# A change to a kernel

A Trainium2 kernel in raw Bass. Each change is traced through the code before it is run; then its result is given, and at the end why.

## The inputs

From the reference program:

~~~python
D_MODEL = 1024
BATCH = 1
SEQ = 512
DEPTH = 1
MIX_WIDTH = D_MODEL
MOBA_WIDTH = MIX_WIDTH // 2
MOBA_HEAD_DIM = 64
MOBA_HEADS = MOBA_WIDTH // MOBA_HEAD_DIM
MOBA_BLOCK = 256
MOBA_TOPK = 3
QUERY_CHUNK = 128
GDN_WIDTH = MIX_WIDTH - MOBA_WIDTH
GDN_HEAD_DIM = 128
GDN_HEADS = GDN_WIDTH // GDN_HEAD_DIM
GDN_CONV = 4
GDN_CHUNK = 64
IN_SPLITS = (MOBA_WIDTH,) * 4 + (GDN_WIDTH,) * 4 + (GDN_HEADS, GDN_HEADS)
IN_WIDTH = sum(IN_SPLITS)
RMS_EPS = 1e-6
NEG_INF = -1e30
A_HEADS = 4
A_DK = 128
A_DV = 128
A_CHUNK = 64
A_QK_W = A_HEADS * A_DK
A_V_W = A_HEADS * A_DV
B_HEADS = 8
B_KV_GROUPS = 2
B_HPG = B_HEADS // B_KV_GROUPS
B_HEAD_DIM = 64
B_Q_W = B_HEADS * B_HEAD_DIM
B_KV_W = B_KV_GROUPS * B_HEAD_DIM
CMP_LEN = 32
CMP_STRIDE = 16
CMP_HIDDEN = 256
SEL_LEN = 64
SEL_TOPK = 16
WINDOW = 512
Q_BLOCK = 128
FORCE_SCORE = 1e4
NEG = -1e30
ROPE_THETA = 500000.0
ROT_DIM = B_HEAD_DIM // 4
D_FF = 4 * D_MODEL
EPS = 1e-6
N_IN = int(sum(IN_SIZES))
def setup_inputs(seed=0):
    out = dict(first_inputs(seed))
    for name, value in second_inputs(seed + 1).items():
        if name != "x":
            out[name + "_2"] = value
    return out
def setup_inputs(seed=0):
    import zlib
    import numpy as np
    out = dict(_drawn_inputs(seed))
    spreads = {}
    factors = {'norm1_g_2': 5.4,
     'lb_param_2': 2.814,
     'hgrn_norm_g_2': 8.0,
     'cmp_pe_k_2': 8.0,
     'cmp_pe_v_2': 38.128,
     'cmp_w1_k_2': 2.87,
     'cmp_w2_k_2': 2.875,
     'norm2_g_2': 14.184,
     'final_g_2': 7.791}
    for name, (base, spread) in spreads.items():
        noise = np.random.default_rng([zlib.crc32(name.encode()), seed]).standard_normal(out[name].shape)
        drawn = base * np.exp(spread * noise) if base else spread * noise
        out[name] = __import__('jax').numpy.asarray(drawn.astype(out[name].dtype))
    for name, factor in factors.items():
        out[name] = (out[name] * factor).astype(out[name].dtype)
    return out
~~~

## The kernel

This version passes the check below. Parts that the changes do not touch are left out, as marked.

~~~python
from contextlib import ExitStack
import numpy as np
import concourse.bass as bass
from concourse import mybir
F32 = mybir.dt.float32
F32R = mybir.dt.float32r
I32 = mybir.dt.int32
ALU = mybir.AluOpType
ACT = mybir.ActivationFunctionType
AX = mybir.AxisListType.X
P = 128
T = 512
NT = T // P
D = 1024
KD = D // P
NC = 512
EPS = 1e-6
BIG = 1e30
H1, DH = 8, 64
HG, DG = 4, 128
N_CMP, CMP_C = 31, 32
# ... lines 22 to 25 left out
UPS = 4
# ... lines 27 to 31 left out
GATE_SLABS = 4
# ... lines 33 to 36 left out
U_DZ = U_D1 + UPS * D1_SLABS
# ... lines 38 to 42 left out
U_GATE = U_Q2 + UPS * Q2_SLABS
U_BR = U_GATE + UPS * GATE_SLABS
# ... lines 45 to 47 left out
SLAB_DZ = SLAB_D1 + D1_SLABS
# ... lines 49 to 51 left out
SLAB_AI = SLAB_B2 + B2_SLABS
SLAB_Q2 = SLAB_AI + 1
SLAB_GATE = SLAB_Q2 + Q2_SLABS
SLAB_BR = SLAB_GATE + GATE_SLABS
# ... lines 56 to 63 left out
    at, out = 0, {}
# ... lines 65 to 113 left out
def two_blocks(nc, units, consts, params, x, w_ba, norm_post, final_g, positions, pe_kv, w1_kv, w2_kv, out):
# ... lines 115 to 117 left out
    def sb(name, shape, dtype, at):
        return nc.alloc_sbuf_tensor_at(name, shape, dtype, offset=base + int(at * KB))
    with ctx:
# ... lines 121 to 124 left out
        SMALL = sb("small", [P, 384], F32, 14.5)
# ... lines 126 to 128 left out
        X = sb("residual", [P, NT, D], F32, 48)
        ht_hi = sb("ht_hi", [P, KD, T], F32R, 64)
        ht_lo = sb("ht_lo", [P, KD, T], F32R, 80)
        def const(name):
            a, b = CONST_COLS[name]
            return C[:, a:b]
        def param(name, k=0, n=1):
            a = PARAM_COLS[name][0] + k
            return PAR[:, a:a + n]
        ident = const("ident")
        PB = sb("feature_major", [P, 20, T], F32, 96)
# ... lines 140 to 161 left out
        acc = [nc.alloc_psum_tensor(f"acc{b}", [P, NC], F32) for b in range(4)]
        aux = [nc.alloc_psum_tensor(f"aux{b}", [P, NC], F32) for b in range(4)]
# ... lines 164 to 172 left out
        acc_out = [sem(f"acc_out{b}") for b in range(4)]
# ... lines 174 to 176 left out
        flip_lo = sem("flip_lo")
        stored = sem("stored")
        class Steps:
            def __init__(self, eng, semaphore):
                self.eng, self.sem, self.at, self.made = eng, semaphore, 0, 0
            def __call__(self, instruction):
                self.at = self.at + 1
# ... lines 184 to 193 stand in the diff
                self.at = start + count * per
        def alone(eng):
            eng.sem_inc(wait_passed, 1)
# ... lines 197 to 201 left out
        def weight_piece(pe, unit, j, b, k0, hi, lo, slab, first, last, tokens_out):
# ... lines 203 to 222 left out
        def weight_slab(pe, unit, hi, lo, slab, tokens_out, units=UPS, operand=None, in_turn=False):
            together = units - 2 if in_turn else units
            order = [(j, b) for j in range(together) for b in range(4)]
            order += [(j, b) for b in range(4) for j in range(together, units)]
            for j, b in order:
# ... lines 228 to 239 stand in the diff
            if b < 3:
                eng.wait_ge(acc_ready[b], slab + 1)
            else:
                eng.wait_ge(unit_used, last_unit + 1)
        def flip_on_tensor(pe, source, chunks, count, tiles_ready):
            for k in range(chunks):
                n = count + k
                if n >= 4:
                    pe.wait_ge(flip_lo, n - 3)
                    pe.wait_ge(flip_hi, n - 3)
                for t in range(NT):
                    if k == 0 and tiles_ready is not None:
                        pe.wait_ge(tiles_ready, t + 1)
                    done = nc.tensor.transpose(aux[k % 4][:, t * P:(t + 1) * P], source(t, k), ident)
                done.then_inc(flipped, 1)
# ... lines 255 to 258 left out
        def flip_lo_part(eng, hi, lo, chunks, count, weight):
            for k in range(chunks):
                eng.wait_ge(flip_hi, count + k + 1)
                nc.vector.scalar_tensor_tensor(out=lo[:, k], in0=aux[k % 4][:], scalar=weight(k),
                                               in1=hi[:, k].bitcast(F32), op0=ALU.mult,
                                               op1=ALU.subtract).then_inc(flip_lo, 1)
        FLIP1, FLIP_MIXED = 0, KD
        FLIP2 = FLIP_MIXED + KD
        FLIP_A, FLIP_B = FLIP2 + KD, FLIP2 + KD + 4
        FLIP3 = FLIP_B + 4
        def rsqrt(step, v, y, t):
            step(nc.vector.tensor_scalar(y.bitcast(I32), v.bitcast(I32), -0.5, float(0x5f3759df),
                                         ALU.mult, ALU.add))
            for _ in range(3):
                step(nc.vector.scalar_tensor_tensor(out=t, in0=y, scalar=-0.5, in1=y,
                                                    op0=ALU.mult, op1=ALU.mult))
                step(nc.vector.tensor_tensor(t, t, v, ALU.mult))
                step(nc.vector.scalar_tensor_tensor(out=y, in0=t, scalar=1.5, in1=y,
                                                    op0=ALU.add, op1=ALU.mult))
        def small(a, n):
            return SMALL[:, a:a + n]
# ... lines 280 to 284 left out
        go_ss, go_rs, t32, nega = small(272, 16), small(288, 16), small(304, 32), small(336, 4)
# ... lines 286 to 293 left out
        values_used = sem("values_used")
        STEPS = H1 * NT
        MOBA, SELECTED, WINDOW = 0, STEPS, 2 * STEPS
        class Banks:
            def __init__(self, scores, flips, values, q_st, pr, pt):
                self.scores, self.flips, self.values = scores, flips, values
# ... lines 300 to 307 stand in the diff
                        return
                    pair, (h, t) = n // 8, divmod(n % 8, NT)
                    if n % 8 == 0:
                        pe.wait_ge(q_staged, i * 2 + (first // 8 + pair + 1))
                    if n >= B.ring:
                        pe.wait_ge(biased, i * BODY + (first + n - B.ring + 1))
# ... lines 314 to 337 left out
                for n in range(BODY):
                    scores(n + B.ring - 1)
                    fill(1)
                    flip(n)
# ... lines 342 to 349 stand in the diff
                    nc.scalar.activation(B.pt[:, n % 2, :w], B.flips[n % len(B.flips)][:, :w],
                                         ACT.Copy).then_inc(probs_out, 1)
                for n in range(BODY + B.lag):
                    if n < BODY:
                        w = (n % NT + 1) * P
                        act.wait_ge(biased, i * BODY + (first + n + 1))
                        nc.scalar.activation(B.pr[:, n % B.ring, :w], B.pr[:, n % B.ring, :w], ACT.Exp,
                                             scale=-1.0, bias=nmin[:, n:n + 1],
                                             accum_out=psum_[:, n:n + 1]).then_inc(probs, 1)
                    if n >= B.lag:
                        move(n - B.lag)
                after_body(i)
# ... lines 362 to 403 left out
        on = {n: sem(n) for n in names}
# ... lines 405 to 410 left out
        def spread(column, n):
            return column.unsqueeze(2).to_broadcast([P, HG, n])
# ... lines 413 to 415 left out
        PB2 = sb("feature_major_2", [P, 16, T], F32, 96)
        PA2 = sb("token_major_2", [P, 3, NT, NC], F32, 128)
        VH, AG, VSW = PA2[:, 0], PA2[:, 1], PA2[:, 2]
        YB = sb("y_b", [P, NT, NC], F32, 152)
        OA = sb("hgrn_out", [P, NT, HG, DG], F32, 152)
        hn = ("F", "LF", "KK", "B", "E", "EI", "ET", "QD", "KD", "KL", "QL", "KTM", "AM", "SS", "SQ")
# ... lines 422 to 431 stand in the diff
        hid4 = sb("cmp_hidden_4", [P, 2, 2, 4, CMP_C], F32, 130)
        hid = sb("cmp_hidden", [P, 2, 2, 2, CMP_C], F32, 132)
        pe = sb("cmp_positions", [P, 2, 16], F32, 133)
# ... lines 435 to 464 stand in the diff
        w1_in = [sem(f"w1_in{j}") for j in range(2)]
        w1_used = sem("w1_used")
# ... lines 467 to 475 stand in the diff
            done.then_inc(on["h_ktflip"], 1)
# ... lines 477 to 491 left out
            for t in range(NT):
# ... lines 493 to 495 left out
                if t:
# ... lines 497 to 502 stand in the diff
            with pe.Fori(0, B2_SLABS) as i:
                weight_slab(pe, i * UPS + U_B2, ht_hi, ht_lo, i + SLAB_B2, False, operand=(flip_lo, FLIP2))
            weight_slab(pe, U_AI, ht_hi, ht_lo, SLAB_AI, True)
            for b in range(4):
                pe.wait_ge(acc_out[b], SLAB_Q2)
# ... lines 508 to 578 stand in the diff
            flip_on_tensor(pe, lambda t, k: xn[:, t, k * P:(k + 1) * P], KD, FLIP3, on["normalized3"])
            with pe.Fori(0, FF_HALVES) as f:
                with pe.Fori(0, FF1_SLABS) as i:
                    weight_slab(pe, f * U_HALF + i * UPS + U_FF, ht_hi, ht_lo, f * SLABS_HALF + i + SLAB_FF, False,
                                operand=(flip_lo, FLIP3))
# ... lines 584 to 603 left out
        def act_second(act):
# ... lines 605 to 620 left out
            nc.scalar.activation(c1, c1, ACT.Tanh, scale=0.5).then_inc(on["lb_tanh"], 1)
            for by_token in (False, True):
                with act.Fori(2 * by_token, 2 * by_token + 2) as h:
                    hgrn_head_on_scalar(act, h)
                    for b in range(4):
                        wait_bank(act, b, h + SLAB_Q2, h * UPS + (U_Q2 + UPS - 1))
                        target = PA2[:, h + -1, b] if by_token else PB2[:, h * 4 + (8 + b)]
# ... lines 628 to 647 stand in the diff
                        act.wait_ge(w1_used, ab + 1)
                        act.dma_start(w1[:, ab].rearrange("p a b -> p (a b)"), w1_kv[1, ab])\
# ... lines 650 to 683 stand in the diff
                nc.scalar.activation(xn[:, t], X[:, t], ACT.Square,
                                     accum_out=ss[:, t:t + 1]).then_inc(on["x3_squares"], 1)
            flip_hi_part(act, ht_hi, KD, FLIP3, lambda k: param("norm2", k))
            with act.Fori(0, FF_HALVES) as f:
                with act.Fori(0, FF1_SLABS) as i:
                    for b in range(4):
                        act.wait_ge(on["fflo_s"], f * 16 + i * 4 + 1)
# ... lines 691 to 702 left out
        def dve_second(eng, step):
# ... lines 704 to 733 left out
            V.tensor_tensor(c1, param("lb", 0, 4), param("lb", 4, 4), ALU.subtract).then_inc(on["lb_in"], 1)
# ... lines 735 to 737 left out
            step(V.tensor_scalar(c1, c1, -0.5, 0.5, ALU.mult, ALU.add))
# ... lines 739 to 745 stand in the diff
                                ALU.add).then_inc(on["h_f"], 1)
                eng.wait_ge(on["h_lf"], h + 1)
                step(V.tensor_scalar(HB["KK"][:], HB["F"][:], -1.0, 1.0, ALU.mult, ALU.add))
                V.tensor_tensor_scan(HB["B"][:], const("restart"), HB["LF"][:], 0.0, ALU.mult,
                                     ALU.add).then_inc(on["h_b"], 1)
# ... lines 751 to 787 left out
                                       op1=ALU.add).then_inc(on["h_states"], 1)
# ... lines 789 to 821 stand in the diff
                tokens = kc2[:, kv].rearrange("p g (c l two) -> p l (g c) two", l=8, two=2)[:, :, :, 0]
                for ab in range(2):
                    done = V.tensor_tensor(
                        xc[:, kv, ab].rearrange("p l g c -> p l (g c)"), tokens,
                        pe[:, kv, 8 * ab:8 * ab + 8].unsqueeze(2).to_broadcast([P, 8, 2 * CMP_C]), ALU.add)
# ... lines 827 to 866 stand in the diff
                attention_on_vector(
                    eng, first, branch_banks, step, lambda i, pair: PB2[:, i * 2 + (8 + pair)],
                    lambda h: const("causal"),
# ... lines 870 to 892 stand in the diff
                for b in range(4):
                    wait_bank(eng, b, slab, last_unit)
                    cols = X[:, b, bass.ts(n, NC)]
                    V.tensor_tensor(cols, cols, acc[b][:], ALU.add).then_inc(acc_out[b], 1)
# ... lines 897 to 904 left out
                        V.tensor_tensor(ff_s[:, b], ff_r[:, b], ff_r[:, b], ALU.mult).then_inc(on["square_s"], 1)
# ... lines 906 to 916 left out
            for t in range(NT):
                V.scalar_tensor_tensor(out=xn[:, t], in0=X[:, t], scalar=rstd[:, t:t + 1], in1=fin_w[:],
                                       op0=ALU.mult, op1=ALU.mult).then_inc(on["final_s"], 1)
        def sp_rest(sp):
            rows = out.rearrange("(t p) d -> p t d", p=P)
            for t in range(NT):
# ... lines 923 to 930 stand in the diff
            sp.dma_start(X[:], x.rearrange("(t p) d -> p t d", p=P)).then_inc(x_in, 16)
            sp.dma_start(C[:], consts).then_inc(consts_in, 16)
            sp.dma_start(PAR[:], params).then_inc(consts_in, 16)
            for j in range(RING):
                sp.dma_start(raw[:, j].rearrange("p k n -> p (k n)"), units[j]).then_inc(raw_in[j], 16)
# ... lines 936 to 945 left out
            def split(unit, i, j, reused):
                pool.wait_ge(raw_in[j], i * 16 + 16)
                if reused:
                    pool.wait_ge(unit_used, unit - (PARTS - 1))
                    alone(pool)
                slot = j % PARTS
                nc.gpsimd.tensor_tensor(w_hi[:, slot], raw[:, j], one, ALU.mult).then_inc(hi_split, 1)
                pool.wait_ge(hi_split, unit + 1)
                nc.gpsimd.tensor_tensor(w_lo[:, slot], raw[:, j], w_hi[:, slot].bitcast(F32),
                                        ALU.subtract).then_inc(w_split, 1)
# ... lines 956 to 1076 left out
        def _(act):
# ... lines 1078 to 1137 left out
            for n in range(O1_SLABS):
                for b in range(4):
                    wait_bank(act, b, n + SLAB_O1, n * UPS + (U_O1 + UPS - 1))
                    nc.scalar.activation(xn[:, b, n * NC:(n + 1) * NC], acc[b][:], ACT.Square,
                                         accum_out=half_ss[:, 4 * n + b:4 * n + b + 1])\
                        .then_inc(on["mixed_squares"], 1)
            act_second(act)
# ... lines 1145 to 1151 stand in the diff
                step(V.tensor_scalar(ss, ss, 1.0 / width, EPS, ALU.mult, ALU.add))
                rsqrt(step, ss, rstd, tmp4)
# ... lines 1154 to 1198 left out
                V.tensor_reduce(sums[:, n // 4, :, n % 4], sq[:], AX, ALU.add).then_inc(on["g_reduced"], 1)
# ... lines 1200 to 1303 left out
def kernel(**inputs):
# ... lines 1305 to 1307 left out
    w, w2 = a["w_in"][0], a["w_in_2"][0]
    q2 = w2[:, 2048:2560].reshape(D, 2, 4, DH).transpose(0, 2, 1, 3).reshape(D, NC)
    kv = w2[:, 2560:3328]
    gate = w2[:, 3352:5400]
    at = lambda m, *starts: [m[:, c:c + NC] for c in starts]
# ... lines 1313 to 1323 stand in the diff
        slabs += [a["w_ff1_2"][0][:, half][:, i * NC:(i + 1) * NC] for i in range(FF1_SLABS)]
        slabs += [a["w_ff2_2"][0][half, n:n + NC] for n in (0, NC)]
# ... lines 1326 to 1362 left out
~~~

## The check

Each version is built for the chip and then run in the instruction-level simulator with its race detector on. The run must end, and the outputs must be finite and agree with the reference within bounds. A version can fail by a data race, a semaphore race, a deadlock, NaN or inf, wrong values, a read of memory that it has not written, or a refusal by the build. The simulator fills memory that was never written with NaN and refuses most reads of bytes that still belong to an earlier tile.

## Change 1, to the kernel above

~~~diff
--- before.py
+++ after.py
@@ -184,10 +184,10 @@
                 self.made += 1
                 instruction.then_inc(self.sem, 1)
                 self.eng.wait_ge(self.sem, self.at)
-            def loop(self, count, per):
+            def loop(self, count, per, first=0):
                 start = self.at
-                with self.eng.Fori(0, count) as i:
-                    self.at = i * per + start
+                with self.eng.Fori(first, first + count) as i:
+                    self.at = i * per + (start - first * per)
                     before = self.made
                     yield i
                     assert self.made - before == per, (self.made - before, per)
@@ -228,12 +228,12 @@
                 if operand is not None and b == 0:
                     pe.wait_ge(operand[0], operand[1] + (2 * j + 2))
                 weight_piece(pe, unit + j, j, b, 2 * j, hi, lo, slab, j == 0, j == units - 1, tokens_out)
-        def slab_in_pieces(pe, unit, hi, lo, slab, tokens_out):
+        def slab_in_pieces(pe, unit, hi, lo, slab, tokens_out, units=UPS):
             at = [0]
             def fill(n):
-                for p in range(at[0], min(at[0] + n, 4 * UPS)):
+                for p in range(at[0], min(at[0] + n, 4 * units)):
                     j, b = divmod(p, 4)
-                    weight_piece(pe, unit + j, j, b, 2 * j, hi, lo, slab, j == 0, j == UPS - 1, tokens_out)
+                    weight_piece(pe, unit + j, j, b, 2 * j, hi, lo, slab, j == 0, j == units - 1, tokens_out)
                 at[0] += n
             return fill
         def wait_bank(eng, b, slab, last_unit):
@@ -300,8 +300,8 @@
                 self.q_st, self.pr, self.pt, self.ring = q_st, pr, pt, len(scores)
                 self.lag = max(1, self.ring - 2)
         BODY = 2 * 8
-        def attention_on_tensor(pe, first, B, keys, values, filler):
-            with pe.Fori(0, 2) as i:
+        def attention_on_tensor(pe, first, B, keys, values, filler, bodies=(0, 2)):
+            with pe.Fori(*bodies) as i:
                 fill = filler(i)
                 def scores(n):
                     if n >= BODY:
@@ -342,8 +342,8 @@
                     if n:
                         weigh(n - 1)
                 weigh(BODY - 1)
-        def attention_on_scalar(act, first, B, after_body):
-            with act.Fori(0, 2) as i:
+        def attention_on_scalar(act, first, B, after_body, bodies=(0, 2)):
+            with act.Fori(*bodies) as i:
                 def move(n):
                     w = (n % NT + 1) * P
                     act.wait_ge(probs_flipped, i * BODY + (first + n + 1))
@@ -422,10 +422,10 @@
         HB = {n: sb(f"hgrn_{n}", [P, T], F32, 160 + 2 * i) for i, n in enumerate(hn)}
         HB["KT"] = HB["F"]
         rope = sb("rope_tables", [P, 2, T], F32, 190)
-        rope_t = sb("rope_temp", [P, 4, T], F32, 194)
+        rope_t = sb("rope_temp", [P, 2, T], F32, 194)
         pos = sb("positions_sb", [P, T], I32, 202)
         kz2 = sb("k_padded_2", [P, 2, 2, T], F32, 160)
-        kc2 = sb("cmp_tokens", [P, 2, 2, T], F32, 168)
+        kc2 = sb("cmp_tokens", [P, 2, 2, T], F32, 198)
         xc = sb("cmp_blocks", [P, 2, 2, 8, 2, CMP_C], F32, 176)
         w1 = sb("cmp_w1", [P, 2, 8, 256], F32, 96)
         w2 = sb("cmp_w2", [P, 2, 2, P], F32, 128)
@@ -435,30 +435,29 @@
         kcz = sb("cmp_keys", [P, 2, CMP_C], F32, 133.25)
         sg = sb("branch_gates", [P, NT, N_GATE], F32, 133.5)
         vcz = sb("cmp_values", [P, 2, 4, DH], F32, 134)
-        lc = sb("cmp_logits", [P, 8, CMP_C], F32, 184)
-        pc = sb("cmp_probs", [P, 8, CMP_C], F32, 185)
-        pct = sb("cmp_probs_t", [P, 2, P], F32, 186)
+        lc = sb("cmp_logits", [P, NT, 8, CMP_C], F32, 184)
+        pc = sb("cmp_probs", [P, NT, 8, CMP_C], F32, 188)
+        pct = sb("cmp_probs_t", [P, NT, 2, P], F32, 192)
         q_st2 = sb("q_staged_2", [P, 2, T], F32, 168)
         pr2 = sb("probs_2", [P, 2, T], F32, 172)
         pt2 = sb("probs_t_2", [P, 2, T], F32, 176)
         branch_banks = Banks([aux[0], aux[1]], [aux[2]], [aux[3]], q_st2, pr2, pt2)
         gate_a = sb("gate_tanh_a", [P, 8, T], F32, 96)
-        gate_b = sb("gate_tanh_b", [P, 8, T], F32, 184)
-        ya_hi, ya_lo = sb("ya_hi", [P, 4, T], F32R, 160), sb("ya_lo", [P, 4, T], F32R, 168)
-        yb_hi, yb_lo = sb("yb_hi", [P, 4, T], F32R, 112), sb("yb_lo", [P, 4, T], F32R, 120)
-        MM = sb("merged", [P, 4, T], F32, 176)
+        gate_b = sb("gate_tanh_b", [P, 8, T], F32, 180)
+        ya_hi, ya_lo = sb("ya_hi", [P, 4, T], F32R, 120), sb("ya_lo", [P, 4, T], F32R, 196)
+        yb_hi, yb_lo = sb("yb_hi", [P, 4, T], F32R, 112), sb("yb_lo", [P, 4, T], F32R, 160)
         mt_hi, mt_lo = sb("mt_hi", [P, KD, T], F32R, 128), sb("mt_lo", [P, KD, T], F32R, 144)
-        TM = sb("merged_b", [P, 2, T], F32, 200)
+        TM = sb("merged_b", [P, 2, T], F32, 168)
         ff_hi, ff_lo = sb("ff_hi", [P, 16, T], F32R, 96), sb("ff_lo", [P, 16, T], F32R, 128)
         ff_r, ff_s = sb("ff_relu", [P, 4, T], F32, 176), sb("ff_square", [P, 4, T], F32, 184)
         fin_w = sb("final_sb", [P, D], F32, 192)
         c1, c2, dec, h_ss, h_rs = small(16, 4), small(20, 4), small(24, 4), small(32, 16), small(48, 16)
-        mn8, sm8 = small(64, 8), small(72, 8)
+        mn16, sm16 = small(64, 16), small(80, 16)
         names2 = ("x2_squares normalized2 lb_in lb_tanh gate_th h_th h_f h_lf h_b h_exps h_tail h_et "
                  "h_kl h_ktflip h_ktm h_attn h_kv h_states h_o h_oa h_summed rot_ready rot_used roped "
                  "cmp_moved cmp_blocks hid_out hid4_ready cmp_kv cmp_z c_scores c_shift c_exp c_probs "
-                 "c_flip c_flip_out c_values c_out gates_in sine m_merged mt_hi_s mt_lo_s x3_squares "
-                 "normalized3 square_s ffhi_s fflo_s x4_squares final_s trig_in rope_done g_silu ").split()
+                 "c_flip c_flip_out c_values c_out sine m_merged mt_hi_s mt_lo_s x3_squares "
+                 "normalized3 square_s ffhi_s fflo_s x4_squares final_s trig_in g_silu kz_ready hid_zero ").split()
         for n in names2:
             on[n] = sem(n)
         pos_in, fin_in, pe_in, w2_in = sem("pos_in"), sem("fin_in"), sem("pe_in"), sem("w2_in")
@@ -467,9 +466,14 @@
         CHUNKS = HG_CHUNK
         def chunked(buf):
             return buf[:].rearrange("p (t c s) -> p t c s", c=2, s=CHUNKS)
-        ROPED = (8, 9, 10, 11, 12, 14, 15)
-        def hgrn_head_on_tensor(pe, h, fill):
+        FIRST_ROPED, N_ROPED = 8, 7
+        def rotate(pe, bank, ch):
+            nc.tensor.matmul(bank[:], const("rope_swap"), PB2[:, ch], start=True, stop=True)\
+                .then_inc(on["rot_ready"], 1)
+        def hgrn_head_on_tensor(pe, h, fill, with_rotary):
             fill(8)
+            if with_rotary:
+                pe.wait_ge(on["rot_used"], h * 3 - 5)
             pe.wait_ge(on["h_kl"], h + 1)
             for t in range(NT):
                 done = nc.tensor.transpose(aux[0][:, t * P:(t + 1) * P], HB["KL"][:, t * P:(t + 1) * P], ident)
@@ -497,6 +501,9 @@
                     done = nc.tensor.matmul(o, HB["QL"][:, t * P:(t + 1) * P], HB["SS"][:, (t - 1) * P:t * P],
                                             start=False, stop=True)
             done.then_inc(on["h_o"], 1)
+            if with_rotary:
+                for k in range(3):
+                    rotate(pe, aux[k], h * 3 + (FIRST_ROPED - 6 + k))
             fill(3)
         def pe_second(pe):
             flip_on_tensor(pe, lambda t, k: xn[:, t, k * P:(k + 1) * P], KD, FLIP2, on["normalized2"])
@@ -508,71 +515,84 @@
             for by_token in (False, True):
                 with pe.Fori(2 * by_token, 2 * by_token + 2) as h:
                     fill = slab_in_pieces(pe, h * UPS + U_Q2, ht_hi, ht_lo, h + SLAB_Q2, by_token)
-                    hgrn_head_on_tensor(pe, h, fill)
-            pe.wait_ge(on["rope_done"], 1)
-            for n, ch in enumerate(ROPED):
-                if n >= 2:
-                    pe.wait_ge(on["rot_used"], n - 1)
-                nc.tensor.matmul(aux[n % 2][:], const("rope_swap"), PB2[:, ch], start=True,
-                                 stop=True).then_inc(on["rot_ready"], 1)
+                    hgrn_head_on_tensor(pe, h, fill, by_token)
+            fill = slab_in_pieces(pe, U_GATE, ht_hi, ht_lo, SLAB_GATE, False)
+            fill(1)
+            pe.wait_ge(on["rot_used"], N_ROPED)
+            rotate(pe, aux[0], FIRST_ROPED + N_ROPED - 1)
+            fill(7)
             for kv in range(2):
                 pe.wait_ge(on["cmp_blocks"], kv + 1)
                 if kv:
-                    pe.wait_ge(on["hid_out"], 1)
+                    pe.wait_ge(on["rot_used"], N_ROPED + 1)
                 for ab in range(2):
-                    n = 2 * kv + ab
                     pe.wait_ge(w1_in[ab], 16 * (kv + 1))
                     for hh in range(2):
                         for lp in range(8):
-                            o = aux[2 + hh][:, 0:2 * CMP_C].rearrange("p (g c) -> p g c", g=2)[:, :, 0:N_CMP]
+                            bank = aux[2 * (1 - kv) + hh]
+                            o = bank[:, 0:2 * CMP_C].rearrange("p (g c) -> p g c", g=2)[:, :, 0:N_CMP]
                             done = nc.tensor.matmul(o, w1[:, ab, lp, hh * P:(hh + 1) * P],
                                                     xc[:, kv, ab, lp, :, ab:ab + N_CMP],
                                                     start=ab == 0 and lp == 0, stop=ab == 1 and lp == 7)
                     done.then_inc(w1_used, 1)
-            pe.wait_ge(on["hid_out"], 2)
+                if kv == 0:
+                    fill(4)
+            pe.wait_ge(on["hid_out"], 1)
             pe.wait_ge(w2_in, 16)
             for hh in range(2):
-                done = nc.tensor.matmul(aux[0][:, 0:2 * CMP_C], w2[:, 0, hh], hid[:, 0, hh], start=hh == 0,
+                done = nc.tensor.matmul(aux[2][:, 0:2 * CMP_C], w2[:, 0, hh], hid[:, 0, hh], start=hh == 0,
                                         stop=hh == 1)
+            fill(2)
             pe.wait_ge(on["hid4_ready"], 1)
             for g in range(2):
                 for hh in range(2):
-                    done = nc.tensor.matmul(aux[1][:, g * DH:(g + 1) * DH], hid4[:, hh, g], w2[:, 1, hh, 0:DH],
+                    done = nc.tensor.matmul(aux[3][:, g * DH:(g + 1) * DH], hid4[:, hh, g], w2[:, 1, hh, 0:DH],
                                             start=hh == 0, stop=hh == 1)
             done.then_inc(on["cmp_kv"], 1)
             pe.wait_ge(on["cmp_z"], 1)
             for t in range(NT):
                 for c in range(4):
-                    o = aux[0][:, 0:256].rearrange("p (g c k) -> p c g k", g=2, c=4)[:, c]
+                    o = aux[t // 2][:].rearrange("p (t g c k) -> p t c g k", t=2, g=2, c=4)[:, t % 2, c]
                     done = nc.tensor.matmul(o, PB2[:, 8 + c, t * P:(t + 1) * P], kcz[:], start=True, stop=True)
-                done.then_inc(on["c_scores"], 1)
-                pe.wait_ge(on["c_probs"], t + 1)
+                if t % 2:
+                    done.then_inc(on["c_scores"], 1)
+            fill(2)
+            for a in range(2):
+                pe.wait_ge(on["c_probs"], a + 1)
+                for t in range(2):
+                    for g in range(2):
+                        done = nc.tensor.transpose(aux[2 + a][:, (2 * t + g) * P:(2 * t + g + 1) * P],
+                                                   pc[:, 2 * a + t, 4 * g:4 * g + 4], ident)
+                done.then_inc(on["c_flip"], 1)
+            for t in range(NT):
+                pe.wait_ge(on["c_flip_out"], t // 2 + 1)
+                if t >= 2:
+                    pe.wait_ge(on["c_out"], t - 1)
                 for g in range(2):
-                    done = nc.tensor.transpose(aux[1][:, g * P:(g + 1) * P], pc[:, 4 * g:4 * g + 4], ident)
-                done.then_inc(on["c_flip"], 1)
-                pe.wait_ge(on["c_flip_out"], t + 1)
-                if t:
-                    pe.wait_ge(on["c_out"], t)
-                for g in range(2):
-                    done = nc.tensor.matmul(aux[2][:, g * 256:(g + 1) * 256], pct[:, g], vcz[:, g],
+                    done = nc.tensor.matmul(aux[t % 2][:, g * 256:(g + 1) * 256], pct[:, t, g], vcz[:, g],
                                             start=True, stop=True)
                 done.then_inc(on["c_values"], 1)
             pe.wait_ge(on["c_out"], NT)
-            for first, s in ((SELECTED, 0), (WINDOW, 1)):
-                attention_on_tensor(
-                    pe, first, branch_banks, lambda i, pair, h: kz2[:, s, h],
-                    lambda i, pair, h, j: VSW[:, j, s * P + h * DH:s * P + (h + 1) * DH],
-                    lambda i: slab_in_pieces(pe, i * UPS + (U_GATE + 2 * UPS * s), ht_hi, ht_lo,
-                                             i + (SLAB_GATE + 2 * s), False))
+            pe.wait_ge(on["kz_ready"], 1)
+            flip_on_tensor(pe, lambda t, k: AG[:, t, k * P:(k + 1) * P], 4, FLIP_A, None)
+            pe.wait_ge(flip_lo, FLIP_A + 4)
+            def branch_attention(first, s, filler, bodies):
+                attention_on_tensor(pe, first, branch_banks, lambda i, pair, h: kz2[:, s, h],
+                                    lambda i, pair, h, j: VSW[:, j, s * P + h * DH:s * P + (h + 1) * DH],
+                                    filler, bodies)
+            def gate_filler(slabs_before):
+                return lambda i: slab_in_pieces(pe, i * UPS + (U_GATE + UPS * slabs_before), ht_hi, ht_lo,
+                                                i + (SLAB_GATE + slabs_before), False)
+            branch_attention(SELECTED, 0, gate_filler(1), (0, 2))
+            branch_attention(WINDOW, 1, gate_filler(3), (0, 1))
+            branch_attention(WINDOW, 1, lambda i: slab_in_pieces(pe, U_BR, ya_hi, ya_lo, SLAB_BR, False, units=2),
+                             (1, 2))
+            weight_slab(pe, U_BR + 2, ya_hi, ya_lo, SLAB_BR + 1, False, units=2)
             pe.wait_ge(values_used, WINDOW + STEPS + 1)
-            for b in range(4):
-                pe.wait_ge(acc_out[b], SLAB_BR)
-            flip_on_tensor(pe, lambda t, k: AG[:, t, k * P:(k + 1) * P], 4, FLIP_A, None)
             flip_on_tensor(pe, lambda t, k: YB[:, t, k * P:(k + 1) * P], 4, FLIP_B, None)
             with pe.Fori(0, 2) as s:
-                for part, (hi, lo) in enumerate(((ya_hi, ya_lo), (yb_hi, yb_lo))):
-                    weight_slab(pe, s * 4 + (U_BR + 2 * part), hi, lo, s * 2 + (SLAB_BR + part), False, units=2,
-                                operand=(flip_lo, (FLIP_A, FLIP_B)[part]))
+                weight_slab(pe, s * 2 + (U_BR + 4), yb_hi, yb_lo, s + (SLAB_BR + 2), False, units=2,
+                            operand=(flip_lo, FLIP_B))
             for i in range(O2_SLABS):
                 weight_slab(pe, i * UPS + U_O2, mt_hi, mt_lo, i + SLAB_O2, True, operand=(on["mt_lo_s"], 1),
                             in_turn=i == O2_SLABS - 1)
@@ -628,20 +648,21 @@
                         nc.scalar.activation(target, acc[b][:], ACT.Copy).then_inc(acc_out[b], 1)
             for b in range(4):
                 act.wait_ge(acc_out[b], SLAB_GATE)
-            nc.scalar.activation(AG, AG, ACT.Silu).then_inc(on["g_silu"], 1)
-            act.wait_ge(on["h_summed"], HG + 1)
-            act.dma_start(pe[:].rearrange("p a b -> p (a b)"), pe_kv).then_inc(pe_in, 16)
-            act.dma_start(w2[:].rearrange("p a b c -> p (a b c)"), w2_kv).then_inc(w2_in, 16)
+            def move_tokens(kv, ch):
+                for g in range(2):
+                    src = PB2[g * DH:(g + 1) * DH, ch]
+                    act.dma_start(kc2[0:DH, kv, g], src).then_inc(on["cmp_moved"], 16)
+                    act.dma_start(kc2[DH:P, kv, g, 0:T - 1], src[:, 1:T]).then_inc(on["cmp_moved"], 16)
+            act.wait_ge(on["roped"], 5)
+            move_tokens(0, 12)
             for ab in range(2):
                 act.dma_start(w1[:, ab].rearrange("p a b -> p (a b)"), w1_kv[0, ab]).then_inc(w1_in[ab], 16)
+            act.dma_start(pe[:].rearrange("p a b -> p (a b)"), pe_kv).then_inc(pe_in, 16)
+            move_tokens(1, 15)
+            act.dma_start(w2[:].rearrange("p a b c -> p (a b c)"), w2_kv).then_inc(w2_in, 16)
+            nc.scalar.activation(AG, AG, ACT.Silu).then_inc(on["g_silu"], 1)
             nc.scalar.activation(sg[:], VSW[:, :, 2 * P:2 * P + N_GATE], ACT.Tanh, scale=0.5)\
                 .then_inc(on["gate_th"], 1)
-            act.wait_ge(on["rope_done"], 2)
-            for kv in range(2):
-                for g in range(2):
-                    src = PB2[g * DH:(g + 1) * DH, 12 + kv]
-                    act.dma_start(kc2[0:DH, kv, g], src).then_inc(on["cmp_moved"], 16)
-                    act.dma_start(kc2[DH:P, kv, g, 0:T - 1], src[:, 1:T]).then_inc(on["cmp_moved"], 16)
             for kv in range(2):
                 if kv == 0:
                     for ab in range(2):
@@ -650,34 +671,43 @@
                             .then_inc(w1_in[ab], 16)
                 else:
                     act.wait_ge(w1_used, 4)
+                act.wait_ge(on["hid_zero"], 1)
                 for hh in range(2):
                     done = nc.scalar.activation(
                         hid[:, kv, hh, :, 0:N_CMP],
-                        aux[2 + hh][:, 0:2 * CMP_C].rearrange("p (g c) -> p g c", g=2)[:, :, 0:N_CMP],
+                        aux[2 * (1 - kv) + hh][:, 0:2 * CMP_C].rearrange("p (g c) -> p g c", g=2)[:, :, 0:N_CMP],
                         ACT.Gelu_apprx_tanh)
                 done.then_inc(on["hid_out"], 1)
-            for t in range(NT):
-                act.wait_ge(on["c_shift"], t + 1)
-                nc.scalar.activation(pc[:], lc[:], ACT.Exp).then_inc(on["c_exp"], 1)
-                act.wait_ge(on["c_flip"], t + 1)
-                nc.scalar.activation(pct[:].rearrange("p g q -> p (g q)"), aux[1][:, 0:2 * P],
+            for a in range(2):
+                half = slice(2 * a, 2 * a + 2)
+                act.wait_ge(on["c_shift"], a + 1)
+                nc.scalar.activation(pc[:, half], lc[:, half], ACT.Exp).then_inc(on["c_exp"], 1)
+            for a in range(2):
+                half = slice(2 * a, 2 * a + 2)
+                act.wait_ge(on["c_flip"], a + 1)
+                nc.scalar.activation(pct[:, half].rearrange("p t g q -> p (t g q)"), aux[2 + a][:],
                                      ACT.Copy).then_inc(on["c_flip_out"], 1)
+            for t in range(NT):
                 act.wait_ge(on["c_values"], t + 1)
-                nc.scalar.activation(YB[:, t], aux[2][:], ACT.Copy).then_inc(on["c_out"], 1)
-            for first, s, gate in ((SELECTED, 0, gate_a), (WINDOW, 1, gate_b)):
-                def gates_out(i):
-                    for b in range(4):
-                        wait_bank(act, b, i + (SLAB_GATE + 2 * s), i * UPS + (U_GATE + 2 * UPS * s + UPS - 1))
-                        alone(act)
-                        nc.scalar.activation(gate[:, i * 4 + b], acc[b][:], ACT.Tanh,
-                                             scale=0.5).then_inc(acc_out[b], 1)
-                attention_on_scalar(act, first, branch_banks, gates_out)
+                nc.scalar.activation(YB[:, t], aux[t % 2][:], ACT.Copy).then_inc(on["c_out"], 1)
+            def gates_out(i, gate, at, slabs_before):
+                for b in range(4):
+                    wait_bank(act, b, i + (SLAB_GATE + slabs_before),
+                              i * UPS + (U_GATE + UPS * slabs_before + UPS - 1))
+                    alone(act)
+                    nc.scalar.activation(gate[:, i * 4 + (at + b)], acc[b][:], ACT.Tanh,
+                                         scale=0.5).then_inc(acc_out[b], 1)
+            gates_out(0, gate_a, 0, 0)
             flip_hi_part(act, ya_hi, 4, FLIP_A, lambda k: param("hgrn_norm"))
+            attention_on_scalar(act, SELECTED, branch_banks, lambda i: gates_out(i, gate_a, 4, 1), (0, 1))
+            attention_on_scalar(act, SELECTED, branch_banks, lambda i: gates_out(i, gate_b, -4, 1), (1, 2))
+            attention_on_scalar(act, WINDOW, branch_banks, lambda i: gates_out(i, gate_b, 4, 3), (0, 1))
+            attention_on_scalar(act, WINDOW, branch_banks, lambda i: None, (1, 2))
             flip_hi_part(act, yb_hi, 4, FLIP_B, lambda k: 1.0)
             with act.Fori(0, 2) as s:
                 for b in range(4):
                     act.wait_ge(on["m_merged"], s * 4 + (b + 1))
-                    nc.scalar.activation(mt_hi[:, s * 4 + b], MM[:, b], ACT.Copy, scale=0.5)\
+                    nc.scalar.activation(mt_hi[:, s * 4 + b], gate_b[:, s * 4 + b], ACT.Copy, scale=0.5)\
                         .then_inc(on["mt_hi_s"], 1)
             for t in range(NT):
                 act.wait_ge(acc_out[t], SLAB_FF)
@@ -739,7 +769,14 @@
             for b in range(4):
                 eng.wait_ge(acc_out[b], SLAB_AI)
             step(V.memset(HB["AM"][:], 0.0))
-            for h in step.loop(HG, 12):
+            def rotary(bank, ch, n):
+                turned = rope_t[:, n[1]]
+                eng.wait_ge(on["rot_ready"], n[0] + 1)
+                V.tensor_tensor(turned, bank[:], rope[:, 1], ALU.mult).then_inc(on["rot_used"], 1)
+                step(V.tensor_tensor(PB2[:, ch], PB2[:, ch], rope[:, 0], ALU.mult))
+                eng.wait_ge(on["rot_used"], n[0] + 2)
+                V.tensor_tensor(PB2[:, ch], PB2[:, ch], turned, ALU.add).then_inc(on["roped"], 1)
+            def hgrn_head_on_vector(h, with_rotary):
                 one = bass.ds(h, 1)
                 eng.wait_ge(on["h_th"], h + 1)
                 V.tensor_scalar(HB["F"][:], HB["F"][:], c1[:, one], c2[:, one], ALU.mult,
@@ -789,33 +826,18 @@
                 eng.wait_ge(on["h_oa"], h * 2 + 2)
                 V.tensor_reduce(heads(h_ss)[:, :, one], HB["SQ"][:].rearrange("p (t d) -> p t d", t=NT),
                                 AX, ALU.add).then_inc(on["h_summed"], 1)
-            eng.wait_ge(on["h_summed"], HG + 1)
-            step(V.tensor_scalar(h_ss, h_ss, 1.0 / DG, EPS, ALU.mult, ALU.add))
-            rsqrt(step, h_ss, h_rs, t32[:, 0:16])
-            eng.wait_ge(on["g_silu"], 1)
-            for t in range(NT):
-                step(V.tensor_tensor(OA[:, t], OA[:, t], spread(h_rs[:, t * HG:(t + 1) * HG], DG), ALU.mult))
-                step(V.tensor_tensor(AG[:, t], AG[:, t], OA[:, t].rearrange("p h d -> p (h d)"), ALU.mult))
-            step(V.memset(kz2[:], 0.0))
+                if with_rotary:
+                    for k in range(3):
+                        rotary(aux[k], h * 3 + (FIRST_ROPED - 6 + k), (h * 3 + (k - 6), k % 2))
+            for h in step.loop(2, 12):
+                hgrn_head_on_vector(h, False)
             eng.wait_ge(on["sine"], 1)
-            V.memset(hid[:], 0.0).then_inc(on["rope_done"], 1)
-            for n, ch in enumerate(ROPED):
-                eng.wait_ge(on["rot_ready"], n + 1)
-                turned = rope_t[:, n % 2]
-                V.tensor_tensor(turned, aux[n % 2][:], rope[:, 1], ALU.mult).then_inc(on["rot_used"], 1)
-                step(V.tensor_tensor(PB2[:, ch], PB2[:, ch], rope[:, 0], ALU.mult))
-                eng.wait_ge(on["rot_used"], n + 1)
-                if ch < 14:
-                    V.tensor_tensor(PB2[:, ch], PB2[:, ch], turned, ALU.add).then_inc(on["roped"], 1)
-                else:
-                    for g in range(2):
-                        rows = slice(g * DH, (g + 1) * DH)
-                        step(V.tensor_tensor(kz2[rows, ch - 14, g], PB2[rows, ch], rope_t[rows, n % 2], ALU.add))
-            eng.wait_ge(on["gate_th"], 1)
-            V.tensor_scalar(sg[:], sg[:], 0.5, 0.5, ALU.mult, ALU.add).then_inc(on["gates_in"], 1)
-            eng.wait_ge(on["roped"], 5)
-            V.memset(kcz[:], 0.0).then_inc(on["rope_done"], 1)
-            step(V.memset(vcz[:], 0.0))
+            for b in range(4):
+                eng.wait_ge(acc_out[b], SLAB_Q2 + 2)
+            for h in step.loop(2, 15, first=2):
+                hgrn_head_on_vector(h, True)
+            rotary(aux[0], FIRST_ROPED + N_ROPED - 1, (N_ROPED - 1, 0))
+            V.memset(hid[:], 0.0).then_inc(on["hid_zero"], 1)
             eng.wait_ge(pe_in, 16)
             eng.wait_ge(on["cmp_moved"], 16 * 8)
             for kv in range(2):
@@ -827,40 +849,71 @@
                     if ab == 0:
                         step(done)
                 done.then_inc(on["cmp_blocks"], 1)
+            step(V.memset(kcz[:], 0.0))
+            step(V.memset(vcz[:], 0.0))
+            eng.wait_ge(on["h_summed"], HG + 1)
+            step(V.tensor_scalar(h_ss, h_ss, 1.0 / DG, EPS, ALU.mult, ALU.add))
+            rsqrt(step, h_ss, h_rs, t32[:, 0:16])
             eng.wait_ge(on["hid_out"], 2)
             for hh in range(2):
                 done = V.tensor_copy(hid4[:, hh], hid[:, 1, hh].unsqueeze(2).to_broadcast([P, 2, 4, CMP_C]))
                 if hh == 0:
                     step(done)
             done.then_inc(on["hid4_ready"], 1)
+            eng.wait_ge(on["gate_th"], 1)
+            step(V.tensor_scalar(sg[:], sg[:], 0.5, 0.5, ALU.mult, ALU.add))
             eng.wait_ge(on["cmp_kv"], 1)
             for g in range(2):
                 rows = slice(g * DH, (g + 1) * DH)
-                step(V.tensor_copy(kcz[rows, g], aux[0][rows, g * CMP_C:(g + 1) * CMP_C]))
+                step(V.tensor_copy(kcz[rows, g], aux[2][rows, g * CMP_C:(g + 1) * CMP_C]))
             for h in range(4):
                 rows = slice(h * CMP_C, (h + 1) * CMP_C)
-                done = V.tensor_copy(vcz[rows, :, h], aux[1][rows, 0:2 * DH].rearrange("p (g d) -> p g d", g=2))
+                done = V.tensor_copy(vcz[rows, :, h], aux[3][rows, 0:2 * DH].rearrange("p (g d) -> p g d", g=2))
                 if h < 3:
                     step(done)
             done.then_inc(on["cmp_z"], 1)
-            eng.wait_ge(on["gates_in"], 1)
-            for t in range(NT):
-                hide = each_of_8(const("cmp_hide")[:, t * CMP_C:(t + 1) * CMP_C])
-                keep = each_of_8(const("cmp_keep")[:, t * CMP_C:(t + 1) * CMP_C])
-                eng.wait_ge(on["c_scores"], t + 1)
-                step(V.scalar_tensor_tensor(out=lc[:], in0=aux[0][:, 0:256].rearrange("p (h c) -> p h c", h=8),
-                                            scalar=-DH ** -0.5, in1=hide, op0=ALU.mult, op1=ALU.add))
-                step(V.tensor_reduce(mn8, lc[:], AX, ALU.min))
-                V.tensor_tensor(lc[:], mn8.unsqueeze(2).to_broadcast([P, 8, CMP_C]), lc[:],
-                                ALU.subtract).then_inc(on["c_shift"], 1)
-                eng.wait_ge(on["c_exp"], t + 1)
-                step(V.tensor_tensor(pc[:], pc[:], keep, ALU.mult))
-                step(V.tensor_reduce(sm8, pc[:], AX, ALU.add))
-                step(V.tensor_scalar(sm8, sm8, 1e-30, None, ALU.max))
-                step(V.reciprocal(sm8, sm8))
-                step(V.tensor_tensor(sm8, sm8, sg[:, t].rearrange("p (h b) -> p h b", b=3)[:, :, 0], ALU.mult))
-                V.tensor_tensor(pc[:], pc[:], sm8.unsqueeze(2).to_broadcast([P, 8, CMP_C]),
-                                ALU.mult).then_inc(on["c_probs"], 1)
+            eng.wait_ge(on["g_silu"], 1)
+            for t in range(NT):
+                step(V.tensor_tensor(OA[:, t], OA[:, t], spread(h_rs[:, t * HG:(t + 1) * HG], DG), ALU.mult))
+                step(V.tensor_tensor(AG[:, t], AG[:, t], OA[:, t].rearrange("p h d -> p (h d)"), ALU.mult))
+            def tables_of(name, a):
+                table = const(name)[:, 2 * a * CMP_C:2 * (a + 1) * CMP_C].rearrange("p (t c) -> p t c", t=2)
+                return table.unsqueeze(2).to_broadcast([P, 2, 8, CMP_C])
+            def per_row(column):
+                return column.rearrange("p (t h) -> p t h", t=2)
+            def each_column(column):
+                return per_row(column).unsqueeze(3).to_broadcast([P, 2, 8, CMP_C])
+            for a in range(2):
+                half = slice(2 * a, 2 * a + 2)
+                eng.wait_ge(on["c_scores"], a + 1)
+                step(V.scalar_tensor_tensor(out=lc[:, half],
+                                            in0=aux[a][:].rearrange("p (t h c) -> p t h c", t=2, h=8),
+                                            scalar=-DH ** -0.5, in1=tables_of("cmp_hide", a), op0=ALU.mult,
+                                            op1=ALU.add))
+                step(V.tensor_reduce(per_row(mn16), lc[:, half], AX, ALU.min))
+                V.tensor_tensor(lc[:, half], each_column(mn16), lc[:, half], ALU.subtract)\
+                    .then_inc(on["c_shift"], 1)
+            for a in range(2):
+                half = slice(2 * a, 2 * a + 2)
+                eng.wait_ge(on["c_exp"], a + 1)
+                step(V.tensor_tensor(pc[:, half], pc[:, half], tables_of("cmp_keep", a), ALU.mult))
+                step(V.tensor_reduce(per_row(sm16), pc[:, half], AX, ALU.add))
+                step(V.tensor_scalar(sm16, sm16, 1e-30, None, ALU.max))
+                step(V.reciprocal(sm16, sm16))
+                step(V.tensor_tensor(per_row(sm16), per_row(sm16),
+                                     sg[:, half].rearrange("p t (h b) -> p t h b", b=3)[:, :, :, 0], ALU.mult))
+                V.tensor_tensor(pc[:, half], pc[:, half], each_column(sm16), ALU.mult).then_inc(on["c_probs"], 1)
+            step(V.memset(kz2[:], 0.0))
+            eng.wait_ge(on["roped"], N_ROPED)
+            for s in range(2):
+                for g in range(2):
+                    rows = slice(g * DH, (g + 1) * DH)
+                    done = V.tensor_copy(kz2[rows, s, g], PB2[rows, 13 + s])
+                    if (s, g) != (1, 1):
+                        step(done)
+            done.then_inc(on["kz_ready"], 1)
+            eng.wait_ge(on["kz_ready"], 1)
+            flip_lo_part(eng, ya_hi, ya_lo, 4, FLIP_A, lambda k: param("hgrn_norm"))
             eng.wait_ge(on["c_out"], NT)
             for first, branch in ((SELECTED, 1), (WINDOW, 2)):
                 eng.wait_ge(values_used, first + 1)
@@ -870,23 +923,25 @@
                     lambda i, pair, h, t: sg[:, t, bass.ds(i * 6 + (3 * pair + 12 * h + branch), 1)],
                     lambda i, pair, h, t: YB[:, t, bass.ds(i * 2 * DH + (pair * DH + 4 * DH * h), DH)],
                     lambda i, pair: None, 0)
-            flip_lo_part(eng, ya_hi, ya_lo, 4, FLIP_A, lambda k: param("hgrn_norm"))
+            def branch_a_out(s):
+                for b in range(4):
+                    chunk = gate_a[:, s * 4 + b]
+                    wait_bank(eng, b, SLAB_BR + s, U_BR + 2 * s + 1)
+                    V.scalar_tensor_tensor(out=chunk, in0=chunk, scalar=1.0, in1=acc[b][:], op0=ALU.add,
+                                           op1=ALU.mult).then_inc(acc_out[b], 1)
+            branch_a_out(0)
             flip_lo_part(eng, yb_hi, yb_lo, 4, FLIP_B, lambda k: 1.0)
+            branch_a_out(1)
             with eng.Fori(0, 2) as s:
-                slab, unit = s * 2 + SLAB_BR, s * 4 + U_BR
-                eng.wait_ge(on["mt_lo_s"], s * 4 + 1)
                 for b in range(4):
-                    wait_bank(eng, b, slab, unit + 1)
-                    V.scalar_tensor_tensor(out=MM[:, b], in0=gate_a[:, s * 4 + b], scalar=1.0, in1=acc[b][:],
-                                           op0=ALU.add, op1=ALU.mult).then_inc(acc_out[b], 1)
-                for b in range(4):
-                    wait_bank(eng, b, slab + 1, unit + 3)
-                    V.scalar_tensor_tensor(out=TM[:, b % 2], in0=gate_b[:, s * 4 + b], scalar=1.0, in1=acc[b][:],
-                                           op0=ALU.add, op1=ALU.mult).then_inc(acc_out[b], 1)
-                    eng.wait_ge(acc_out[b], slab + 2)
-                    V.tensor_tensor(MM[:, b], MM[:, b], TM[:, b % 2], ALU.add).then_inc(on["m_merged"], 1)
+                    both = gate_b[:, s * 4 + b]
+                    wait_bank(eng, b, s + (SLAB_BR + 2), s * 2 + (U_BR + 5))
+                    V.scalar_tensor_tensor(out=TM[:, b % 2], in0=both, scalar=1.0, in1=acc[b][:], op0=ALU.add,
+                                           op1=ALU.mult).then_inc(acc_out[b], 1)
+                    eng.wait_ge(acc_out[b], s + (SLAB_BR + 3))
+                    V.tensor_tensor(both, gate_a[:, s * 4 + b], TM[:, b % 2], ALU.add).then_inc(on["m_merged"], 1)
                     eng.wait_ge(on["mt_hi_s"], s * 4 + (b + 1))
-                    V.scalar_tensor_tensor(out=mt_lo[:, s * 4 + b], in0=MM[:, b], scalar=0.5,
+                    V.scalar_tensor_tensor(out=mt_lo[:, s * 4 + b], in0=both, scalar=0.5,
                                            in1=mt_hi[:, s * 4 + b].bitcast(F32), op0=ALU.mult,
                                            op1=ALU.subtract).then_inc(on["mt_lo_s"], 1)
             def add_to_residual(slab, last_unit, n):
@@ -923,8 +978,6 @@
                 sp.wait_ge(on["final_s"], t + 1)
                 sp.dma_start(rows[:, t], xn[:, t]).then_inc(stored, 16)
             sp.wait_ge(stored, 16 * NT)
-        def each_of_8(table):
-            return table.unsqueeze(1).to_broadcast([P, 8, CMP_C])
         block = ctx.enter_context(nc.Block())
         @block.sync
         def _(sp):
@@ -1145,7 +1198,7 @@
         @block.vector
         def _(eng):
             step = Steps(eng, dve)
-            for count in (values_used, on["g_reduced"], on["h_summed"], on["mt_lo_s"], on["fflo_s"]):
+            for count in (values_used, on["g_reduced"], on["rot_used"], on["h_summed"], on["mt_lo_s"], on["fflo_s"]):
                 eng.sem_inc(count, 1)
             V = nc.vector
             def row_norm(squares, n, width):
@@ -1313,11 +1366,10 @@
     slabs = at(w, 2048, 2560, 3072, 3584, 0, 512, 1024, 1536)
     slabs += at(a["w_out"][0], 0, NC)
     slabs += at(w2, 0, 512, 1024)
-    slabs += [q2, np.concatenate([kv[:, 0:256], kv[:, 256:384], kv[:, 512:640]], axis=1), w2[:, 1536:2048],
+    slabs += [q2, np.concatenate([kv[:, 0:128], kv[:, 256:384], kv[:, 512:640], kv[:, 128:256]], axis=1), w2[:, 1536:2048],
               np.concatenate([kv[:, 384:512], kv[:, 640:768], w2[:, 3328:3352]], axis=1)]
     slabs += at(gate, 0, NC, D, D + NC)
-    for s in range(2):
-        slabs += at(a["w_br_a_2"][0], s * NC) + at(a["w_br_b_2"][0], s * NC)
+    slabs += at(a["w_br_a_2"][0], 0, NC) + at(a["w_br_b_2"][0], 0, NC)
     slabs += [a["w_out_2"][0][:, n:n + NC] for n in (0, NC)]
     for f in range(FF_HALVES):
         half = slice(f * FF // 2, (f + 1) * FF // 2)
~~~

### Trace

1. Hunks in order.
- `Steps.loop` gains `first`; `slab_in_pieces` gains `units`; `attention_on_tensor` and `attention_on_scalar` gain `bodies`.
- Layout: `rope_t` shrinks to 2 slots (194-198), and `kc2` moves to 198-206. `lc`/`pc`/`pct` become 4 KiB each at 184/188/192, and `gate_b` moves to 180-196. `ya_hi` goes to 120, `ya_lo` to 196, `yb_lo` to 160 and `TM` to 168; `MM` is gone.
- PE: the rotary matmuls join HGRN heads 2 and 3 on `aux[0..2]`, plus one on `aux[0]`. Gate slab 0 is spread over compression, the compression banks swap, and FLIP_A moves ahead of attention.
- ScalarE: token moves, weight DMAs, gate copies.
- VectorE: `rotary`, heads split 2+2, batched compressed softmax, late `kz2`, split branch merge.
- `rot_used` gets a seed of 1; the host reorders the K/V columns and the branch slabs.

2. Step counting. For `step.loop(2, 15, first=2)`, `self.at = i*15 + (start - 30)`: i=2 gives start, i=3 gives start+15, and the end is start+30. Each rotary holds one `step`, so 12+3=15. The count holds.

3. Do the columns match the chunks? Slab 1 copies banks to `PB2` chunks 12..15. The host now gives kv[0:128], [256:384], [512:640], [128:256]. Chunks 8..14 are rotated (7 of them), chunk 15 is the raw value, and `kz2` takes 13+s. `move_tokens(0, 12)` and `(1, 15)` agree.

4. `rot_used`, seed 1. Head 2 waits for 1, head 3 for 4 (three uses done), the last rotate for 7 (six uses), and compression kv=1 for 8 (seven uses). VectorE waits for n+2 after its own multiply, that is the seed plus n+1 uses. All are met without a cycle.

5. Are compression banks free? kv=0 writes `aux[2]`/`aux[3]`; `aux[2]` was freed by `rot_used` 7, and `cmp_blocks` 1 follows head 3's `h_oa` wait. kv=1 writes `aux[0]`/`aux[1]` after `rot_used` 8. The second layer reuses 2 and 3 after `hid_out` 1 and `hid4_ready`. Scores use 0 and 1 after `cmp_z`; flips use 2 and 3 after `c_probs`, which follows the `cmp_z` reads. Values on `aux[t % 2]` wait for `c_flip_out` and, for t=2, `c_out` 1. Scores there have been consumed, because `c_probs` 2 was waited for. The banks close. The per-head bank use in the left-out lines cannot be checked.

6. Overwritten SBUF. `w1` (96-112), `w2` (128-130) and `pe` (133-133.125) are loaded after `roped` 5, which is signalled in head 3 after its h_oa wait. `xc` at 176-184 lies over KD..KTM, read by PE before `h_o`. `kc2` at 198-206 does not meet `rope_t` (end 198); it meets `pos` at 202-204, whose use is behind `sine`. `gate_b` covers `pct` only after the fourth `c_values`. `ya_hi` covers chunks 12..15: VectorE waited for `cmp_moved` 128 and read 13/14 before `kz_ready`, which PE waits for before the flips that ScalarE awaits. `ya_lo` ends at 204. `yb_lo` replaces `kz2` only after FLIP_B. These are ordered.

7. Written before read? The `hid` memset signals `hid_zero`, which ScalarE waits for. The shifted half of `kc2` lacks column 511, while `tokens` takes even positions, at most 510. The softmax halves match `aux[a]`: 2*8*32=512 columns. No unwritten byte is found.

8. Weight pieces. Gate slab 0 gets 1+7+4+2+2=16 = 4*4. Selected bodies carry slabs 1 and 2, window body 0 slab 3, and window body 1 branch slab 0 (8 pieces). ScalarE drains slab 0 before attention, then 1, 2, 3; indices are 4..7 of `gate_a`, then `1*4-4+b`=0..3, then 4..7 of `gate_b`. Branch units U_BR+0, 2, 4, 6 match the host order a0, a1, b0, b1. PE's a1 waits for `branch_a_out(0)`, and VectorE needs nothing later from PE to reach it. FLIP_A (24..27) needs `flip_lo` at most 24, already reached. No cycle.

9. Merge. b=0, s=0: `wait_bank(SLAB_BR+2)`, TM[0] written, wait `acc_out` SLAB_BR+3, add into `gate_b[:, 0]`, then `mt_hi_s` before `mt_lo`. That wait implies the add is complete. TM alternates, and b=2 rewrites TM[0] after b=0's add was waited for. The old guard `eng.wait_ge(on["mt_lo_s"], s * 4 + 1)` protected VectorE's reads of `MM` from VectorE's own rewrite; chunks are no longer reused, so dropping it closes.

10. The same question for `rope_t`: is each slot's reader finished before its rewrite? Slots are `k % 2` within a head: head 3 gives n=3 slot 0, n=4 slot 1, n=5 slot 0. n=5 rewrites slot 0 after n=4's `step` has waited for an instruction later than n=3's add. Head 2's n=2 (slot 0) to n=3 (slot 0) has a whole head between.

11. After head 3 comes `rotary(aux[0], FIRST_ROPED + N_ROPED - 1, (N_ROPED - 1, 0))`: n=6, slot 0 again, straight after n=5 in slot 0. n=5 ends with `V.tensor_tensor(PB2[:, ch], PB2[:, ch], turned, ALU.add).then_inc(on["roped"], 1)`, reading slot 0. The next VectorE instruction is `V.tensor_tensor(turned, bank[:], rope[:, 1], ALU.mult)`, writing slot 0. Between them stands only `rot_ready` 7. PE gives that after `rot_used` 7, reached by n=5's multiply, which precedes its add. No wait names `roped` 6. The old `n % 2` gave n=5 slot 1 and n=6 slot 0, so this adjacency is new.

12. Does queue order cover it? The Trainium skill's PSUM page says ScalarE and VectorE queues are FIFO, yet the VectorE page says an unheld next instruction starts earlier, and the DRAIN is no visibility fence; its measurement is of read after write. For a write after a read it does not say. A detector that wants a semaphore between them reports this pair.

13. Space: the highest end seen goes from 204 to 206 KiB above `base`; `base` is in left-out lines, so no total can be formed. Left-out uses of `rope_t` slots 2 and 3 also cannot be checked.

14. Weighing: counts, banks and the merge close. The one open place is `rope_t` slot 0 between rotary 5 and 6, an unsynchronised rewrite on VectorE behind its reader. Values would probably still come out right, so the expected failure is a detector report, with moderate confidence.

Verdict before the run: it fails with a data race (chance of passing: 50 in 100).

### Result

The version was refused by the build.

~~~text
AssertionError: scalar_tensor_tensor: in1 lowers to [[3329, 128], [32, 2], [0, 8], [1, 32]], which has 3 free dimensions of more than one element; the compiler back end takes at most two besides the partition dimension (contiguous dimensions merge: slice or rearrange the operand so that they do, or issue one scalar_tensor_tensor per outer index) (the compiler back end: "ScalarTensorTensor instruction requires 2D or 3D inputs")
  line 1412, in kernel: two_blocks(nc, out=result, **aps)
  line 1198, in two_blocks: @block.vector
  line 1356, in _: dve_second(eng, step)
  line 889, in dve_second: step(V.scalar_tensor_tensor(out=lc[:, half],
~~~

## Trying a fix

The message refuses `in1` of the `scalar_tensor_tensor` at line 889, called through 1356 and 1198. `tables_of("cmp_hide", a)` gives `[32, 2]` for two token tiles, `[0, 8]` for heads and `[1, 32]` for columns; `[3329, 128]` is the partition dimension. Step 0 between two real steps cannot merge, so three free dimensions remain against a limit of two. The change introduced this by batching two tiles. One instruction per tile restores the old `[0, 8]`, `[1, 32]` operand and keeps the batched rest. The other three-dimensional table use, `cmp_keep`, is a `tensor_tensor`, which the message does not name. Step 11 found a separate fault: rotary 6 rewrites `rope_t` slot 0 with no wait on rotary 5's reading add. Slot 1 was last read by rotary 4, before rotary 5's waited `step`.

~~~diff
--- before.py
+++ after.py
@@ -837,5 +837,5 @@
             for h in step.loop(2, 15, first=2):
                 hgrn_head_on_vector(h, True)
-            rotary(aux[0], FIRST_ROPED + N_ROPED - 1, (N_ROPED - 1, 0))
+            rotary(aux[0], FIRST_ROPED + N_ROPED - 1, (N_ROPED - 1, 1))
             V.memset(hid[:], 0.0).then_inc(on["hid_zero"], 1)
             eng.wait_ge(pe_in, 16)
@@ -887,8 +887,13 @@
                 half = slice(2 * a, 2 * a + 2)
                 eng.wait_ge(on["c_scores"], a + 1)
-                step(V.scalar_tensor_tensor(out=lc[:, half],
-                                            in0=aux[a][:].rearrange("p (t h c) -> p t h c", t=2, h=8),
-                                            scalar=-DH ** -0.5, in1=tables_of("cmp_hide", a), op0=ALU.mult,
-                                            op1=ALU.add))
+                for t in range(2):
+                    n = 2 * a + t
+                    hide = const("cmp_hide")[:, n * CMP_C:(n + 1) * CMP_C]
+                    step(V.scalar_tensor_tensor(out=lc[:, n],
+                                                in0=aux[a][:, t * 256:(t + 1) * 256].rearrange(
+                                                    "p (h c) -> p h c", h=8),
+                                                scalar=-DH ** -0.5,
+                                                in1=hide.unsqueeze(1).to_broadcast([P, 8, CMP_C]),
+                                                op0=ALU.mult, op1=ALU.add))
                 step(V.tensor_reduce(per_row(mn16), lc[:, half], AX, ALU.min))
                 V.tensor_tensor(lc[:, half], each_column(mn16), lc[:, half], ALU.subtract)\
~~~

Each table operand now has two free dimensions, and the two instructions cover the same 512 columns. The two added steps lie outside `step.loop`, so no asserted count changes, and no space is added. Slot 1 closes the reuse pair of step 11. The remaining risk is a refusal of the `cmp_keep` product, which still has three free dimensions, or a race or wrong value that the build refusal hid; passing is somewhat more likely than not. Chance of passing: 62 in 100.

The patched version passed the check.

The pass confirms that the per-tile `scalar_tensor_tensor` is accepted and that `cmp_keep` may keep three free dimensions in a `tensor_tensor`; the patched version was not run on a chip. The split cures the refusal and gives up one batched instruction per half, with one more `step` wait. Slot 1 had no run of its own, so neither the race of step 11 nor the need for that hunk is proven. The check asked for no further change.

## Why change 1 failed

The rule comes from the message: a `scalar_tensor_tensor` operand may keep two free dimensions after contiguous ones merge. Before the change, `each_of_8` gave one tile's table as only heads by columns. The dense `in0` and `out` merge, so only `in1` is refused. The operand from `each_column` stays at two even in the batch, because its t and h dimensions (steps 8 and 1, counts 2 and 8) merge before the broadcast.

On a chip. The build refuses this version, so no program exists and nothing reaches a chip.

The trace in hindsight. No step tested the new operand's form. Step 7 handled the line only as "The softmax halves match `aux[a]`: 2*8*32=512 columns", a count of elements; a matching count does not make a legal operand.

Steps 11 and 12 named a second place, the rewrite of `rope_t` slot 0. The build stopped first, and the patched version moves the last rotary to slot 1, so no run shows whether the detector would have reported the pair. The suspicion rests on the printed order of waits, and steps 10 and 11 recount that order correctly. Whatever its worth, a refusal by the build ranks ahead of it, and the verdict named the wrong kind of failure. Step 14 is false where it calls that slot "the one open place": the form of `in1` was open too, and it is what the build refused.

Step 6 places the fourth `c_values` before `gate_b` covers `pct`; `gate_b` is 180 to 196 and `pct` 192 to 196, so the overlap and order stand.

To carry over. When a change batches a `scalar_tensor_tensor` over one more index, write each operand's free dimensions as step and count, merge the contiguous ones, and count what remains against two. A step-0 broadcast between two real dimensions merges with neither.
